# Self-attention scores: distance bias moved to ScalarE, and the VectorE bias, scale and row maximum fused

A Trainium2 kernel in raw Bass, reviewed for correctness before it was run.

## The reference

~~~python
import jax, jax.numpy as jnp
from jax import lax
import numpy as np
D_MODEL = 1024
BATCH = 1
SEQ = 256
DEPTH = 2
ATT_HEADS = 4
D_ATT = D_MODEL // 2
ATT_DV = D_ATT // ATT_HEADS
ATT_DK = ATT_DV // 2
CC_CH = D_MODEL // 4
CC_GROUPS = 4
CC_K = 31
SC_CH = D_MODEL // 4
SC_K = 3
D_MIX = D_ATT + CC_CH + SC_CH
Q_COLS = ATT_HEADS * 2 * ATT_DK
K_COLS = ATT_HEADS * 2 * ATT_DK
V_COLS = ATT_HEADS * ATT_DV
CC_COLS = 2 * CC_CH
SC_COLS = 3 * SC_CH
D_IN = Q_COLS + K_COLS + V_COLS + CC_COLS + SC_COLS
D_FF = ((8 * D_MODEL // 3 + 255) // 256) * 256
MEM_LEN = 256
XA_HEADS = 4
XA_HD = D_MODEL // XA_HEADS
Q_BLOCK = 128
EPS = 1e-6
kernel_name = "hymba_style_diffattn_conformer_shortconv_hybrid"
def rms_norm(x, g):
    xf = x.astype(jnp.float32)
    y = xf * lax.rsqrt(jnp.mean(xf * xf, axis=-1, keepdims=True) + EPS)
    return (y * g.astype(jnp.float32)).astype(x.dtype)
def layer_norm(x, g, b):
    xf = x.astype(jnp.float32)
    mu = jnp.mean(xf, axis=-1, keepdims=True)
    var = jnp.mean(jnp.square(xf - mu), axis=-1, keepdims=True)
    y = (xf - mu) * lax.rsqrt(var + EPS)
    return (y * g.astype(jnp.float32) + b.astype(jnp.float32)).astype(x.dtype)
def swiglu(h, w_gate, w_up, w_down):
    return (jax.nn.silu(h @ w_gate) * (h @ w_up)) @ w_down
def causal_depthwise_conv(u, w):
    k_w, c = w.shape
    return lax.conv_general_dilated(
        u, w[:, None, :].astype(u.dtype), window_strides=(1,), padding=[(k_w - 1, 0)],
        dimension_numbers=("NWC", "WIO", "NWC"), feature_group_count=c)
def diff_attention(q, k, v, lam, slopes):
    b, t = q.shape[0], q.shape[1]
    n_blocks = t // Q_BLOCK
    kpos = jnp.arange(t)
    scale = ATT_DK ** -0.5
    def block(i):
        start = i * Q_BLOCK
        qb = lax.dynamic_slice_in_dim(q, start, Q_BLOCK, axis=1)
        s = jnp.einsum("bqhcd,bkhcd->bhcqk", qb, k).astype(jnp.float32) * scale
        dist = (start + jnp.arange(Q_BLOCK))[:, None] - kpos[None, :]
        bias = -slopes[:, None, None] * dist.astype(jnp.float32)[None]
        s = jnp.where((dist >= 0)[None, None, None], s + bias[None, :, None], -jnp.inf)
        p = jax.nn.softmax(s, axis=-1)
        a = p[:, :, 0] - lam * p[:, :, 1]
        return jnp.einsum("bhqk,bkhd->bqhd", a.astype(v.dtype), v)
    out = lax.map(block, jnp.arange(n_blocks))
    return jnp.moveaxis(out, 0, 1).reshape(b, t, ATT_HEADS, ATT_DV)
def setup_inputs(seed: int = 0) -> dict:
    key = jax.random.key(seed)
    ks = iter(jax.random.split(key, 40))
    def nrm(shape, scale):
        return jax.random.normal(next(ks), shape, jnp.float32) * scale
    def gain(shape):
        return 1.0 + nrm(shape, 0.02)
    L, D, F = DEPTH, D_MODEL, D_FF
    return {
        "x": nrm((BATCH, SEQ, D), 1.0),
        "mem": nrm((BATCH, MEM_LEN, D), 1.0),
        "ffn1_norm": gain((L, D)),
        "ffn1_w_gate": nrm((L, D, F), D ** -0.5),
        "ffn1_w_up": nrm((L, D, F), D ** -0.5),
        "ffn1_w_down": nrm((L, F, D), F ** -0.5),
        "mix_norm": gain((L, D)),
        "w_in": nrm((L, D, D_IN), D ** -0.5),
        "lam_q1": nrm((L, ATT_DK), 0.1),
        "lam_k1": nrm((L, ATT_DK), 0.1),
        "lam_q2": nrm((L, ATT_DK), 0.1),
        "lam_k2": nrm((L, ATT_DK), 0.1),
        "diff_subln": gain((L, ATT_DV)),
        "cc_dw": nrm((L, CC_K, CC_CH), CC_K ** -0.5),
        "cc_dw_b": nrm((L, CC_CH), 0.01),
        "cc_ln_g": gain((L, CC_CH)),
        "cc_ln_b": nrm((L, CC_CH), 0.01),
        "sc_dw": nrm((L, SC_K, SC_CH), SC_K ** -0.5),
        "w_out": nrm((L, D_MIX, D), D_MIX ** -0.5),
        "xa_norm": gain((L, D)),
        "mem_norm": gain((L, D)),
        "xa_wq": nrm((L, D, XA_HEADS * XA_HD), D ** -0.5),
        "xa_wkv": nrm((L, D, 2 * XA_HEADS * XA_HD), D ** -0.5),
        "xa_wo": nrm((L, XA_HEADS * XA_HD, D), D ** -0.5),
        "ffn2_norm": gain((L, D)),
        "ffn2_w_gate": nrm((L, D, F), D ** -0.5),
        "ffn2_w_up": nrm((L, D, F), D ** -0.5),
        "ffn2_w_down": nrm((L, F, D), F ** -0.5),
        "final_norm": gain((D,)),
    }
def reference(x, mem, ffn1_norm, ffn1_w_gate, ffn1_w_up, ffn1_w_down, mix_norm, w_in,
              lam_q1, lam_k1, lam_q2, lam_k2, diff_subln, cc_dw, cc_dw_b, cc_ln_g, cc_ln_b,
              sc_dw, w_out, xa_norm, mem_norm, xa_wq, xa_wkv, xa_wo, ffn2_norm, ffn2_w_gate,
              ffn2_w_up, ffn2_w_down, final_norm):
    b, t, _ = x.shape
    slopes = 2.0 ** (-8.0 * jnp.arange(1, ATT_HEADS + 1, dtype=jnp.float32) / ATT_HEADS)
    for l in range(DEPTH):
        x = x + 0.5 * swiglu(rms_norm(x, ffn1_norm[l]), ffn1_w_gate[l], ffn1_w_up[l], ffn1_w_down[l])
        z = rms_norm(x, mix_norm[l]) @ w_in[l]
        zq, zk, zv, zc, zs = jnp.split(
            z, np.cumsum([Q_COLS, K_COLS, V_COLS, CC_COLS])[:].tolist(), axis=-1)
        lam_init = 0.8 - 0.6 * float(np.exp(-0.3 * l))
        lam = (jnp.exp(jnp.sum(lam_q1[l].astype(jnp.float32) * lam_k1[l].astype(jnp.float32)))
               - jnp.exp(jnp.sum(lam_q2[l].astype(jnp.float32) * lam_k2[l].astype(jnp.float32)))
               + lam_init)
        q = zq.reshape(b, t, ATT_HEADS, 2, ATT_DK)
        k = zk.reshape(b, t, ATT_HEADS, 2, ATT_DK)
        v = zv.reshape(b, t, ATT_HEADS, ATT_DV)
        o_att = diff_attention(q, k, v, lam, slopes)
        o_att = (rms_norm(o_att, diff_subln[l]) * (1.0 - lam_init)).reshape(b, t, D_ATT)
        ca, cg = jnp.split(zc, 2, axis=-1)
        u = ca * jax.nn.sigmoid(cg)
        u = causal_depthwise_conv(u, cc_dw[l]) + cc_dw_b[l]
        o_cc = jax.nn.silu(layer_norm(u, cc_ln_g[l], cc_ln_b[l]))
        gb, gc, hs = jnp.split(zs, 3, axis=-1)
        o_sc = gb * causal_depthwise_conv(gc * hs, sc_dw[l])
        x = x + jnp.concatenate([o_att, o_cc, o_sc], axis=-1) @ w_out[l]
        hq = (rms_norm(x, xa_norm[l]) @ xa_wq[l]).reshape(b, t, XA_HEADS, XA_HD)
        kv = rms_norm(mem, mem_norm[l]) @ xa_wkv[l]
        mk, mv = jnp.split(kv.reshape(b, MEM_LEN, 2, XA_HEADS, XA_HD), 2, axis=2)
        mk, mv = mk[:, :, 0], mv[:, :, 0]
        s = jnp.einsum("bqhd,bmhd->bhqm", hq, mk).astype(jnp.float32) * (XA_HD ** -0.5)
        p = jax.nn.softmax(s, axis=-1).astype(mv.dtype)
        o = jnp.einsum("bhqm,bmhd->bqhd", p, mv).reshape(b, t, XA_HEADS * XA_HD)
        x = x + o @ xa_wo[l]
        x = x + 0.5 * swiglu(rms_norm(x, ffn2_norm[l]), ffn2_w_gate[l], ffn2_w_up[l], ffn2_w_down[l])
    return rms_norm(x, final_norm)
_drawn_inputs = setup_inputs
def setup_inputs(seed=0):
    import zlib
    import numpy as np
    out = dict(_drawn_inputs(seed))
    spreads = {}
    factors = {'ffn1_norm': 3.739,
     'lam_q1': 3.103,
     'lam_k2': 2.801,
     'diff_subln': 4.854,
     'cc_dw_b': 7.347,
     'cc_ln_g': 6.607,
     'cc_ln_b': 8.0,
     'xa_norm': 8.0,
     'mem_norm': 8.0,
     'ffn2_norm': 6.05,
     'final_norm': 2.745}
    for name, (base, spread) in spreads.items():
        noise = np.random.default_rng([zlib.crc32(name.encode()), seed]).standard_normal(out[name].shape)
        drawn = base * np.exp(spread * noise) if base else spread * noise
        out[name] = __import__('jax').numpy.asarray(drawn.astype(out[name].dtype))
    for name, factor in factors.items():
        out[name] = (out[name] * factor).astype(out[name].dtype)
    return out
~~~

## The kernel before

This version passed the check below.

Parts that the change does not touch are left out, as marked.

~~~python
from contextlib import ExitStack
import concourse.bass as bass
from concourse import mybir
F32 = mybir.dt.float32
F32R = mybir.dt.float32r
BF16 = mybir.dt.bfloat16
ALU = mybir.AluOpType
ACT = mybir.ActivationFunctionType
AX_X = mybir.AxisListType.X
P = 128
EPS = 1e-6
NORMS = ("ffn1_norm", "mix_norm", "xa_norm", "ffn2_norm", "mem_norm")
D, T, L, F = 1024, 256, 2, 2816
HEADS, DK, DV = 4, 64, 128
CC, KC, KS = 256, 31, 3
XH, XD = 4, 256
KD = D // P
TT = T // P
N = 512
CF = P
STEPS = F // CF
LAST = STEPS - 1
BLOCK = 2048
RING = 3 * BLOCK
LOADS = 16
SLOTS_H = 4
OUT_ORDER = (3, 2, 0, 1)
AHEAD = 0
PIECES = ((0, 4),)
FFN_BLOCKS = 3 * STEPS
MIDDLE = 11 + 8 + 4 + 4 + 4
NB = 2 * FFN_BLOCKS + MIDDLE
NIN, NKV, NOUT, NQ, NO = 13, 8, 4, 6, 4
X_PARTS = ((0, 1), (1, 2), (2, 4), (4, 6), (6, 8))
# ... lines 35 to 64 left out
RING_BLOCKS = [((l,) + name, width) for l in range(L) for name, width in layer_blocks(l)]
INDEX = {name: i for i, (name, width) in enumerate(RING_BLOCKS)}
# ... lines 67 to 75 left out
PLACE, BEFORE = ring_places()
LINE = 64
SHIFT = 16
GROUP = 1024
RING_APART = RING + LINE * (RING // GROUP)
# ... lines 81 to 106 left out
PLACE_HI, PLACE_LO = places(hi_is_shifted), places(lo_is_shifted)
TRANSFERS = [2 if (name[1] == "q" and name[2] >= 4) or (name[1] == "in" and name[2] in (7, 8)) or (
# ... lines 109 to 111 left out
A_PAIR = (1, 0, 2, 3)
A_CC, A_SC, A_ATT = 0, 2, 4
C_GAIN = 0
C_SUB = C_GAIN + 8 * len(NORMS)
C_CCW = C_SUB + 1
C_CCB = C_CCW + 2 * KC
C_LNG = C_CCB + 2
C_LNB = C_LNG + 2
C_SCW = C_LNB + 2
C_LAM = C_SCW + 2 * KS
C_INIT = C_LAM + 4 * DK
C_REST = C_INIT + 1
NPAR = C_REST + 1
K_ID = 0
K_MEAN = K_ID + P
K_DIST = K_MEAN + P
NCONST = K_DIST + TT * T
MASKED = 1e30
# ... lines 130 to 139 left out
def hymba_kernel(nc, x_d, mem_d, memT_d, w_d, par_d, const_d, fin_d, out_d):
    ctx = ExitStack()
    with ctx:
        def sb(name, shape, dt=F32):
            return ctx.enter_context(nc.sbuf_tensor(name, shape, dt))
        def sem(name):
            return ctx.enter_context(nc.semaphore(name))
        def overlay(first, second):
            with nc.sbuf_tensor(*first) as early:
                pass
            return early, ctx.enter_context(nc.sbuf_tensor(*second))
        def signals(name, events):
            return Signals(sem(name), events)
        w_raw = sb("w_raw", [P, RING])
# ... lines 154 to 249 left out
        GG = ctx.enter_context(nc.psum_tensor("G", [P, 4, N], F32))
        G = [GG[:, i, :] for i in range(4)]
        DD = ctx.enter_context(nc.psum_tensor("D", [P, 4, N], F32))
        DB = [DD[:, i, :] for i in range(4)]
# ... lines 254 to 291 left out
        s_spread = sem("spread_root_ready")
        s_xcopy = sem("x_copied_from_psum")
        s_gu = sem("gate_up_scaled")
        s_silu = sem("silu_ready")
        s_h = sem("h_ready")
        s_hhi = sem("hT_hi_ready")
        s_hlo = sem("hT_lo_ready")
        s_piece = sem("last_piece_summed")
        s_sqr = sem("last_squares_ready")
        s_bias = sem("last_bias_ready")
        s_root = sem("last_root_ready")
        s_recip = sem("last_rinv_ready")
        s_gained = sem("x_times_final_gain")
        s_fin = [sem(f"final_ready{i}") for i in range(4)]
        s_mhi = sem("mem_hi_ready")
        s_mlo = sem("mem_lo_ready")
        conv_pe = signals("conv_pe", ["uT", "sT", "gbT", "mean", "var"])
        conv_act = signals("conv_act", ["sig", "uT", "gbc", "sT", "gbT", "sc0", "acchi", "schi", "sqhi", "std",
                                        "cchi"])
        conv_dve = signals("conv_dve", ["u", "gch", "sc", "acc", "acclo", "sq", "sclo", "sqlo", "norm", "cclo"])
        att_pe = signals("att_pe", "kT0 kT1 S0 S1 S2 aT0 pv0 aT1 pv1 aT2 pv2 oT0 oT1".split())
        att_act = signals("att_act", ("q0 q1 k kT v elam exp0 kv0 kv1 aT0 exp1 kv2 o0 sso0 kv3 aT1 exp2 on0 kv4 aT2 o1 kv5 "
                                      "oT0 oT1").split())
        att_dve = signals("att_dve", ("lam2 qlo0 qlo1 klo max0 biased1 max1 lam a0 kvlo0 kvlo1 max2 a1 kvlo2 a2 kvlo3 kvlo4 sso1 kvlo5 on1 "
                                      "oT0 oT1").split())
        att_pool = signals("att_pool", ["bias", "ro0", "ro1"])
        xa_pe = signals("xa_pe", "q0 S0 S1 pT0 pT1 pv0 S2 pv1 S3 pT2 pT3 pv2 pv3".split())
        xa_act = signals("xa_act", "hq0 hq1 exp0 exp1 hq2 pT0 hq3 pT1 oT0 oT1 exp2 exp3 pT2 pT3 oT2 oT3".split())
        xa_dve = signals("xa_dve", "hq0 hq1 max0 p0 max1 p1 pT0 hq2 hq3 pT1 oT0 max2 oT1 p2 max3 p3 pT2 pT3 oT2 oT3".split())
        SCALE = DK ** -0.5
        XSCALE = XD ** -0.5
        GROUPS = ((0, 0, 4), (1, 0, 2), (1, 2, 2))
        SLOPES = [2.0 ** (-8.0 * (h + 1) / HEADS) for h in range(HEADS)]
        def part(i):
            return slice(PLACE[i], PLACE[i] + RING_BLOCKS[i][1])
        def part_hi(i):
            return slice(PLACE_HI[i], PLACE_HI[i] + RING_BLOCKS[i][1])
        def part_lo(i):
            return slice(PLACE_LO[i], PLACE_LO[i] + RING_BLOCKS[i][1])
        def heads(l, stage):
            return [i for i, ((bl, bs, n), _) in enumerate(RING_BLOCKS)
                    if (bl, bs) == (l, stage) and (n in (0, 1, 2, 3) if stage in ("in", "q") else n[0] == "gu" and n[1] < 2)]
        def after_ffn(l, f):
            return heads(l, "in") if f == 0 else heads(l + 1, "ffn1") if l + 1 < L else []
        def last_of(l, stage):
            n = {"ffn1": ("last",), "ffn2": ("last",), "out": NOUT - 1, "o": NO - 1}[stage]
            return INDEX[l, stage, n]
        LAST_STAGES = ("ffn1", "out", "o", "ffn2")
        FACTORS = (0.5, 1.0, 1.0, 0.5)
        ENDS = ((0, 0, N), (0, N, D), (1, 0, N), (1, N, D))
# ... lines 342 to 351 left out
        def two_banks(l, f, c):
            return slice(0, 2) if last_stage(l, f"ffn{f + 1}") and c % 2 == 0 else slice(2, 4)
        def norms_by_token(q):
            return (0, 1, 2, None, None, 3, 4, None)[q] + 1
# ... lines 356 to 372 left out
        STAT_BANKS = (DB[1], DB[1], DB[3], DB[1])
        def channels(d):
            return DB[d // 2][:, d % 2 * T:(d % 2 + 1) * T]
        STORED = ((0, 0, N), (0, N, D), (1, 0, N), (1, N, D))
# ... lines 377 to 387 left out
        K_BANKS = (DD[:, 2:4, :], GG[:, 0:2, :])
        def pair(bank):
            return bank[:, :].rearrange("p (k t) -> p k t", k=2)
        HQ = (GG[:, 0:2, :], GG[:, 2:4, :], DD[:, 0:2, :], DD[:, 2:4, :])
        XA_S = G
        XA_PT = (G[2], G[3], G[0], G[1])
        XA_O = G
        S_BANKS = (DD[:, 0:2, :], GG[:, 0:2, :], GG[:, 2:4, :])
        Q_BANKS = (GG[:, 2:4, :], GG[:, 0:2, :])
        AT, PV = DB[0], DB[1]
        MEAN, VAR = G[2], G[3]
        block = ctx.enter_context(nc.Block())
        @block.sync
        def _(sp):
# ... lines 402 to 449 left out
            for i, ((l, stage, n), _) in enumerate(RING_BLOCKS):
# ... lines 451 to 453 left out
                if i == 11:
                    sp.dma_start(const[:, K_MEAN:K_DIST], const_d[:, K_MEAN:K_DIST]).then_inc(s_mean, 16)
                if (l, stage, n) == (0, "ffn1", ("down", 2)):
                    load_par(0)
                if (l, stage, n) == (0, "ffn1", ("down", 6)):
                    sp.dma_start(const[:, K_DIST:], const_d[:, K_DIST:]).then_inc(s_const, 16)
                if (l, stage, n) == (0, "ffn1", ("down", 4)):
                    sp.wait_ge(s_xT, KD)
# ... lines 462 to 476 left out
        def _(pool):
# ... lines 478 to 502 left out
            for l in range(L):
# ... lines 504 to 514 left out
                for t in range(TT):
                    last = nc.gpsimd.tensor_tensor(qslopes[:, t, :], slopes[:, :], rms[:, t:t + 1].to_broadcast([P, HEADS]),
                                                   ALU.mult)
                last.then_inc(att_pool.sem, att_pool.one("bias"))
                for t in range(TT):
                    squares = (att_act, att_dve)[t]
# ... lines 521 to 523 left out
                    rsqrt(ro[:, t, :], varo[:, t, :], varo[:, t, :], HEADS
                          ).then_inc(att_pool.sem, att_pool.one(f"ro{t}"))
                norm(l, 2)
        @block.scalar
        def _(act):
            A = nc.scalar.activation
# ... lines 530 to 536 left out
            def first_hi_part(ks):
                for k in ks:
                    act.wait_ge(s_xT, k + 1)
                    if k >= 4:
                        act.wait_ge(s_alo, k - 3)
                    A(a_hi[:, k, :], first_x(k), ACT.Copy, scale=gain(NORMS[0], k)).then_inc(s_ahi, 1)
            def norm_start(q):
                def high(j):
                    act.wait_ge(s_xup, 4 * (q - 1) + j + 1)
                    for k in (2 * j, 2 * j + 1):
                        A(a_hi[:, k, :], x[:, k, :], ACT.Copy, scale=gain(NORMS[q % 4], k)).then_inc(s_ahi, 1)
                def squares(j):
                    A(squared[j // 2][:, j % 2, :], x[:, 2 * j:2 * j + 2, :].rearrange("p k t -> p (k t)"), ACT.Square,
                      scale=(CC / D if spread(q) else 1 / D) ** 0.5).then_inc(s_sq, 1)
                high(0)
                high(1)
# ... lines 553 to 610 left out
            def spread_root(l, f):
                act.wait_ge(s_bc, 2 * l + f + 1)
                A(rinv_bc[:, :], DB[1][:, 0:T], ACT.Sqrt, bias=eps[:, 0:1]).then_inc(s_spread, 1)
            def broadcast(l, f):
                act.wait_ge(s_bc, 2 * l + f + 1)
                A(rinv_bc[:, :], DB[0][:, 0:T], ACT.Copy, scale=float(CC)).then_inc(s_rbc, 1)
            def memory_hi(l, k):
                act.wait_ge(s_mraw, 16 * l + 16)
                act.wait_ge(s_par, 16 * l + 16)
                A(m_hi[:, k, :], m_raw[:, k, :], ACT.Copy, scale=gain("mem_norm", k)).then_inc(s_mhi, 1)
            def memory_squares(t):
                act.drain()
# ... lines 623 to 666 left out
            def mixer(l):
                def q_hi(ch):
                    act.wait_ge(s_blk, INDEX[l, "in", 0] + 8 + ch)
                    A(qk_hi[:, 2 * ch:2 * ch + 2, :], Q_BANKS[ch][:, :, 0:T], ACT.Copy
                      ).then_inc(att_act.sem, att_act.one(f"q{ch}"))
                norm_start(4 * l + 1)
                split(l, "in", 4)
# ... lines 674 to 680 left out
                split(l, "in", 6)
                act.wait_ge(conv_pe.sem, conv_pe.at(l, "uT"))
                A(u_pad[:, :, KC - 1:], DB[0][:, :].rearrange("p (c t) -> p c t", c=2), ACT.Copy
                  ).then_inc(conv_act.sem, conv_act.one("uT"))
                if l == 0:
                    act.wait_ge(s_mbc, 1)
                    A(rmem_bc[:, :], DB[3][:, 0:T], ACT.Copy, scale=float(CC)).then_inc(s_mrbc, 1)
                split(l, "in", 7)
                act.wait_ge(s_blk, INDEX[l, "in", 0] + 6)
                for t in range(TT):
                    last = A(gbc[:, t, :], G[2 + t][:, :], ACT.Copy, scale=rinv[:, t:t + 1])
                last.then_inc(conv_act.sem, conv_act.one("gbc"))
                split(l, "in", 8)
                split(l, "in", 9)
                q_hi(0)
                act.wait_ge(conv_pe.sem, conv_pe.at(l, "sT"))
                A(s_pad[:, :, KS - 1:], DB[1][:, :].rearrange("p (c t) -> p c t", c=2), ACT.Copy
                  ).then_inc(conv_act.sem, conv_act.one("sT"))
                act.wait_ge(conv_pe.sem, conv_pe.at(l, "gbT"))
                A(gbT[:, :, :], DB[2][:, :].rearrange("p (c t) -> p c t", c=2), ACT.Copy
                  ).then_inc(conv_act.sem, conv_act.one("gbT"))
                act.drain()
                for c in range(2):
                    last = A(accs[:, c, :], s_pad[:, c, 0:T], ACT.Copy, scale=col(C_SCW + c * KS))
                last.then_inc(conv_act.sem, conv_act.one("sc0"))
                split(l, "in", 10)
                q_hi(1)
                split(l, "in", 11)
                split(l, "in", 12)
                act.wait_ge(s_blk, INDEX[l, "in", 0] + 11)
                for t in range(TT):
                    last = A(zqk[:, 1, t, :], G[2 + t][:, :], ACT.Copy, scale=rinv[:, t:t + 1])
                last.then_inc(att_act.sem, att_act.one("k"))
                split(l, "kv", 0)
                split(l, "kv", 1)
                for b in range(2):
                    act.wait_ge(att_pe.sem, att_pe.at(l, f"kT{b}"))
                    last = A(qk_hi[:, HEADS + 2 * b:HEADS + 2 * b + 2, :], pair(DB[1 + b]), ACT.Copy)
                last.then_inc(att_act.sem, att_act.one("kT"))
                act.wait_ge(s_blk, INDEX[l, "in", 0] + 13)
                for t in range(TT):
                    last = A(v_sb[:, t, :], G[t][:, :], ACT.Copy, scale=rinv[:, t:t + 1])
                last.then_inc(att_act.sem, att_act.one("v"))
                act.wait_ge(att_dve.sem, att_dve.at(l, "lam2"))
                A(elam[:, :], lam2[:, :], ACT.Exp).then_inc(att_act.sem, att_act.one("elam"))
                act.wait_ge(s_rmem, 1)
                def exp(g):
                    t, _, n = GROUPS[g]
                    W = P * (t + 1)
                    act.wait_ge(att_dve.sem, att_dve.at(l, f"max{g}"))
                    if g:
                        act.wait_ge(att_pe.sem, att_pe.at(l, f"aT{g - 1}"))
                    for c in range(2):
                        for i in range(n):
                            w = slice(i * W, (i + 1) * W)
                            at = slice(c * n + i, c * n + i + 1)
                            last = A(e_pair[:, c, w], s_groups[g][:, c, w], ACT.Exp, scale=qscale[:, t:t + 1], bias=nmx[:, g, at],
                                     accum_out=den[:, at])
                    last.then_inc(att_act.sem, att_act.one(f"exp{g}"))
                def aT_copy(g):
                    act.wait_ge(att_pe.sem, att_pe.at(l, f"aT{g}"))
                    A(probT[:, :, :], AT[:, :].rearrange("p (k t) -> p k t", k=4), ACT.Copy
                      ).then_inc(att_act.sem, att_act.one(f"aT{g}"))
                def o_copy(t):
                    act.wait_ge(att_pe.sem, att_pe.at(l, ("pv0", "pv2")[t]))
                    for h in range(HEADS):
                        last = A(o_sb[:, h, :], PV[:, h * DV:(h + 1) * DV], ACT.Copy, scale=rsum[:, t, h:h + 1])
                    last.then_inc(att_act.sem, att_act.one(f"o{t}"))
                def k_hi(i):
                    act.wait_ge(s_blk, INDEX[l, "kv", 0] + i + 1)
                    A(kx_hi[:, 2 * i:2 * i + 2, :], K_BANKS[i % 2][:, :, 0:T], ACT.Copy
                      ).then_inc(att_act.sem, att_act.one(f"kv{i}"))
                def v_hi(ch):
                    act.wait_ge(s_blk, INDEX[l, "kv", 0] + 2 * ch + 2)
                    for b in range(2):
                        last = A(vx_hi[:, b, (ch - 2) * N:(ch - 1) * N], kv_banks(ch)[b][:, :], ACT.Copy,
                                 scale=rmem[:, b:b + 1])
                    last.then_inc(att_act.sem, att_act.one(f"kv{ch + 2}"))
                split(l, "kv", 2)
                exp(0)
# ... lines 761 to 769 left out
                for h in range(HEADS):
                    last = A(on_sb[:, 0, h, :], o_sb[:, h, :], ACT.Square, accum_out=sso[:, 0, h:h + 1])
                last.then_inc(att_act.sem, att_act.one("sso0"))
                split(l, "kv", 5)
                k_hi(3)
# ... lines 775 to 778 left out
                split(l, "kv", 6)
                act.wait_ge(att_pool.sem, att_pool.at(l, "ro0"))
                for h in range(HEADS):
                    last = A(on_sb[:, 0, h, :], o_sb[:, h, :], ACT.Copy, scale=ro[:, 0, h:h + 1])
                last.then_inc(att_act.sem, att_act.one("on0"))
                split(l, "kv", 7)
                act.wait_ge(conv_dve.sem, conv_dve.at(l, "sc"))
# ... lines 786 to 790 left out
                split(l, "out", 0)
                act.wait_ge(conv_pe.sem, conv_pe.at(l, "var"))
                A(std[:, :], VAR[:, 0:T], ACT.Sqrt, bias=eps[:, 0:1]).then_inc(conv_act.sem, conv_act.one("std"))
                split(l, "out", 1)
                o_copy(1)
# ... lines 796 to 801 left out
                def o_hi(t):
                    act.wait_ge(att_pe.sem, att_pe.at(l, f"oT{t}"))
                    A(a_hi[:, A_ATT:, tok(t)], G[2 + t][:, :].rearrange("p (h t) -> p h t", h=HEADS), ACT.Copy,
                      scale=gsub[:, 0:1]).then_inc(att_act.sem, att_act.one(f"oT{t}"))
                split(l, "out", 2)
                o_hi(0)
# ... lines 808 to 813 left out
            def cross(l):
# ... lines 815 to 818 left out
                def hq_hi_part(h):
                    if h == 0:
                        act.wait_ge(xa_pe.sem, xa_pe.at(l, "q0"))
                    else:
                        act.wait_ge(s_blk, INDEX[l, "q", 0] + 3 + h)
                    A(hq_hi[:, 2 * h:2 * h + 2, :], HQ[h][:, :, 0:T], ACT.Copy).then_inc(xa_act.sem, xa_act.one(f"hq{h}"))
                def exp(h):
                    act.wait_ge(xa_dve.sem, xa_dve.at(l, f"max{h}"))
                    for t in range(TT):
                        last = A(e_sb[:, h % 2, t, :], s_sb[:, t, 0:T], ACT.Exp, bias=nmx[:, 0, 2 * (h % 2) + t:2 * (h % 2) + t + 1],
# ... lines 829 to 873 left out
            def scaled(i):
                t, lo, hi = STORED[i]
                act.wait_ge(s_recip, t + 1)
                act.wait_ge(s_gained, t + 1)
                A(y[:, t, lo:hi], y[:, t, lo:hi], ACT.Copy, scale=rinv[:, t:t + 1]).then_inc(s_fin[i], 1)
            for p, (t, lo, hi) in enumerate(ENDS):
                act.drain()
# ... lines 881 to 883 left out
                if p in (1, 3):
                    act.drain()
                    act.wait_ge(s_bias, t + 1)
                    A(froot[:, t:t + 1], ssf[:, p:p + 1], ACT.Sqrt, bias=fbias[:, t:t + 1]).then_inc(s_root, 1)
                if p == 2:
                    scaled(1)
# ... lines 890 to 894 left out
        def _(dve):
            V = nc.vector
# ... lines 897 to 906 left out
            def x_update(q, j):
# ... lines 908 to 911 left out
                xs = x[:, 2 * j:2 * j + 2, :]
                V.scalar_tensor_tensor(xs, pair(DB[j]), FACTORS[q % 4], xs, ALU.mult, ALU.add).then_inc(s_xup, 1)
            def norm_lo(q):
                low_part(q, 0)
# ... lines 916 to 923 left out
            def channel_squares(q):
# ... lines 925 to 929 left out
                if not spread(q):
                    V.tensor_tensor(channel_sum, v_sb[:, 1, 0:T], v_sb[:, 1, T:], ALU.add).then_inc(s_chsum, 1)
                    return
                V.tensor_tensor(spread_sum[:, 0, :], v_sb[:, 1, 0:T], v_sb[:, 1, T:], ALU.add)
# ... lines 934 to 1064 left out
            def mixer(l):
# ... lines 1066 to 1069 left out
                for i in range(2):
                    q, k = C_LAM + 2 * i * DK, C_LAM + (2 * i + 1) * DK
                    last = V.scalar_tensor_tensor(lamj[:, i, :], par[:, q:q + DK], 1.0, par[:, k:k + DK],
                                                  ALU.mult, ALU.mult, accum_out=lam2[:, i:i + 1])
                last.then_inc(att_dve.sem, att_dve.one("lam2"))
                V.tensor_scalar(gsub[:, :], col(C_SUB), col(C_REST), -1.0, ALU.mult, ALU.mult)
                split(l, "in", 5)
# ... lines 1077 to 1125 left out
                def q_lo(ch):
                    dve.wait_ge(att_act.sem, att_act.at(l, f"q{ch}"))
                    h = slice(2 * ch, 2 * ch + 2)
                    V.tensor_tensor(qk_lo[:, h, :], Q_BANKS[ch][:, :, 0:T], qk_hi[:, h, :].bitcast(F32), ALU.subtract)
                    dve.drain()
                    V.tensor_tensor(qk_lo[:, h, :], Q_BANKS[ch][:, :, T:], qk_lo[:, h, :].bitcast(F32), ALU.add
                                    ).then_inc(att_dve.sem, att_dve.one(f"qlo{ch}"))
                def k_lo():
                    dve.wait_ge(att_act.sem, att_act.at(l, "kT"))
                    for b in range(2):
                        h = slice(HEADS + 2 * b, HEADS + 2 * b + 2)
                        last = V.tensor_tensor(qk_lo[:, h, :], pair(DB[1 + b]), qk_hi[:, h, :].bitcast(F32), ALU.subtract)
                    last.then_inc(att_dve.sem, att_dve.one("klo"))
                q_lo(0)
                short_conv()
# ... lines 1141 to 1148 left out
                split(l, "kv", 1)
                def kx_lo_part(i):
                    dve.wait_ge(att_act.sem, att_act.at(l, f"kv{i}"))
                    k = slice(2 * i, 2 * i + 2)
                    V.tensor_tensor(kx_lo[:, k, :], K_BANKS[i % 2][:, :, 0:T], kx_hi[:, k, :].bitcast(F32), ALU.subtract)
                    dve.drain()
                    V.tensor_tensor(kx_lo[:, k, :], K_BANKS[i % 2][:, :, T:], kx_lo[:, k, :].bitcast(F32), ALU.add
                                    ).then_inc(att_dve.sem, att_dve.one(f"kvlo{i}"))
                def vx_lo_part(ch):
                    dve.wait_ge(att_act.sem, att_act.at(l, f"kv{ch + 2}"))
                    for b in range(2):
                        w = slice((ch - 2) * N, (ch - 1) * N)
                        last = V.scalar_tensor_tensor(vx_lo[:, b, w], kv_banks(ch)[b][:, :], rmem[:, b:b + 1],
                                                      vx_hi[:, b, w].bitcast(F32), ALU.mult, ALU.subtract)
                    last.then_inc(att_dve.sem, att_dve.one(f"kvlo{ch + 2}"))
                def scores(g):
                    t, h0, n = GROUPS[g]
                    W = P * (t + 1)
                    dve.wait_ge(att_pe.sem, att_pe.at(l, f"S{g}"))
                    if g == 0:
                        dve.wait_ge(att_pool.sem, att_pool.at(l, "bias"))
                    if (l, g) == (0, 0):
                        dve.wait_ge(s_const, 16)
                    dist = const[:, K_DIST + t * T:K_DIST + t * T + W].rearrange("p (c w) -> p c w", c=1
                                                                                 ).to_broadcast([P, 2, W])
                    for i in range(n):
                        w = slice(i * W, (i + 1) * W)
                        last = V.scalar_tensor_tensor(s_groups[g][:, :, w], dist, qslopes[:, t, h0 + i:h0 + i + 1],
                                                      S_BANKS[g][:, :, w], ALU.mult, ALU.add)
                    if g == 1:
                        last.then_inc(att_dve.sem, att_dve.one("biased1"))
                    dve.drain()
                    V.reduce_max(mx[:, 0:2 * n], s_groups[g].rearrange("p c (i w) -> p (c i) w", w=W), AX_X)
                    dve.drain()
                    V.tensor_scalar(nmx[:, g, 0:2 * n], mx[:, 0:2 * n], qscale[:, t:t + 1], -1.0, ALU.mult, ALU.mult
                                    ).then_inc(att_dve.sem, att_dve.one(f"max{g}"))
                def combine(g):
                    t, h0, n = GROUPS[g]
                    W = P * (t + 1)
                    dve.wait_ge(att_act.sem, att_act.at(l, f"exp{g}"))
                    V.reciprocal(rden[:, 0:n], den[:, n:2 * n])
                    V.reciprocal(rsum[:, t, h0:h0 + n], den[:, 0:n])
                    dve.drain()
                    V.scalar_tensor_tensor(rden[:, 0:n], rden[:, 0:n], lam[:, 0:1], den[:, 0:n], ALU.mult, ALU.mult)
                    dve.drain()
                    for i in range(n):
                        w = slice(i * W, (i + 1) * W)
                        last = V.scalar_tensor_tensor(e_pair[:, 0, w], e_pair[:, 1, w], rden[:, i:i + 1],
                                                      e_pair[:, 0, w], ALU.mult, ALU.subtract)
                    last.then_inc(att_dve.sem, att_dve.one(f"a{g}"))
                def o_squares(t):
                    dve.wait_ge(att_act.sem, att_act.at(l, f"o{t}"))
                    for h in range(HEADS):
                        last = V.scalar_tensor_tensor(on_sb[:, t, h, :], o_sb[:, h, :], 1.0, o_sb[:, h, :],
                                                      ALU.mult, ALU.mult, accum_out=sso[:, t, h:h + 1])
                    last.then_inc(att_dve.sem, att_dve.one(f"sso{t}"))
                def o_norm(t):
                    dve.wait_ge(att_pool.sem, att_pool.at(l, f"ro{t}"))
                    for h in range(HEADS):
                        last = V.tensor_scalar(on_sb[:, t, h, :], o_sb[:, h, :], ro[:, t, h:h + 1], None, ALU.mult)
                    last.then_inc(att_dve.sem, att_dve.one(f"on{t}"))
                scores(0)
                scores(1)
                dve.wait_ge(att_act.sem, att_act.at(l, "elam"))
                V.scalar_tensor_tensor(lam[:, :], elam[:, 0:1], col(C_INIT), elam[:, 1:2], ALU.add, ALU.subtract
                                       ).then_inc(att_dve.sem, att_dve.one("lam"))
                taps(range(26, 27))
                combine(0)
# ... lines 1217 to 1235 left out
                split(l, "kv", 6)
                dve.wait_ge(conv_pe.sem, conv_pe.at(l, "mean"))
                for c in range(2):
                    V.tensor_tensor(acc[:, c, :], acc[:, c, :], MEAN[:, 0:T], ALU.subtract)
# ... lines 1240 to 1267 left out
                def o_lo(t):
                    dve.wait_ge(att_act.sem, att_act.at(l, f"oT{t}"))
                    V.scalar_tensor_tensor(a_lo[:, A_ATT:, tok(t)], G[2 + t][:, :].rearrange("p (h t) -> p h t", h=HEADS),
                                           gsub[:, 0:1], a_hi[:, A_ATT:, tok(t)].bitcast(F32), ALU.mult, ALU.subtract
                                           ).then_inc(att_dve.sem, att_dve.one(f"oT{t}"))
                split(l, "out", 2)
                o_lo(0)
# ... lines 1275 to 1281 left out
            def cross(l):
# ... lines 1283 to 1293 left out
                def row_max(h):
# ... lines 1295 to 1299 left out
                    V.tensor_scalar(nmx[:, 0, 2 * (h % 2):2 * (h % 2) + 2], mx[:, 0:2], -1.0, None, ALU.mult
                                    ).then_inc(xa_dve.sem, xa_dve.one(f"max{h}"))
                def normalise(h):
                    dve.wait_ge(xa_act.sem, xa_act.at(l, f"exp{h}"))
# ... lines 1304 to 1364 left out
            def halves_bias(t):
                V.tensor_scalar(fbias[:, t:t + 1], ssf[:, 2 * t:2 * t + 1], EPS, None, ALU.add).then_inc(s_bias, 1)
            def gained_and_scaled(i):
                t, lo, hi = STORED[i]
# ... lines 1369 to 1388 left out
        def _(pe):
            M = nc.tensor.matmul
            TR = nc.tensor.transpose
# ... lines 1392 to 1528 left out
            def first_queries(l, q):
                for i in range(4):
# ... lines 1531 to 1533 left out
                    for h in range(2):
                        last = head_columns(a, whi, wlo, (2 * h, 2 * h + 1), G, range(2 * i, 2 * i + 2), N, ready=8 * q,
                                            low_first=h == 1)
                        if (i, h) == (3, 0):
                            last.then_inc(xa_pe.sem, xa_pe.one("q0"))
                    last.then_inc(s_blk, 1)
            def queries(l, h, between):
# ... lines 1541 to 1723 left out
            def mixer(l):
# ... lines 1725 to 1743 left out
                self_queries(1)
                pe.wait_ge(att_dve.sem, att_dve.at(l, "qlo0"))
                wide(l, "in", 9, a_hi, a_lo, G[2:4], range(4))
                wide(l, "in", 10, a_hi, a_lo, G[2:4], range(4, 8))
                pe.wait_ge(att_dve.sem, att_dve.at(l, "qlo1"))
                wide(l, "in", 11, a_hi, a_lo, G[0:2], range(4))
                pe.wait_ge(conv_act.sem, conv_act.at(l, "gbT"))
                pe.wait_ge(att_act.sem, att_act.at(l, "k"))
                transpose_pairs(lambda t, i: zqk[:, 1, t, i * P:(i + 1) * P], [DB[1], DB[2]], att_pe, ["kT0", "kT1"])
                wide(l, "in", 12, a_hi, a_lo, G[0:2], range(4, 8))
                PRODUCTS = ((qk_hi, qk_hi), (qk_hi, qk_lo), (qk_lo, qk_hi))
                def S(g):
                    t, h0, n = GROUPS[g]
                    W = P * (t + 1)
                    if g == 1:
                        pe.wait_ge(att_act.sem, att_act.at(l, "v"))
                    for i in range(n):
                        for m, (q, k) in enumerate(PRODUCTS):
                            for c in range(2):
                                r = slice(c * DK, (c + 1) * DK)
                                last = M(S_BANKS[g][:, c, i * W:(i + 1) * W], q[r, h0 + i, tok(t)], k[r, HEADS + h0 + i, 0:W],
                                         start=m == 0, stop=m == 2)
                    last.then_inc(att_pe.sem, att_pe.one(f"S{g}"))
                def aT(g):
                    t, _, n = GROUPS[g]
                    pe.wait_ge(att_dve.sem, att_dve.at(l, f"a{g}"))
                    for k in range(n * (t + 1)):
                        last = TR(AT[:, k * P:(k + 1) * P], e_pair[:, 0, k * P:(k + 1) * P], ident)
                    last.then_inc(att_pe.sem, att_pe.one(f"aT{g}"))
                def pv(g):
                    t, h0, n = GROUPS[g]
                    pe.wait_ge(att_act.sem, att_act.at(l, f"aT{g}"))
                    if g == 1:
                        pe.wait_ge(att_act.sem, att_act.at(l, "o0"))
                    for i in range(n):
                        d = slice((h0 + i) * DV, (h0 + i + 1) * DV)
                        for k in range(t + 1):
                            last = M(PV[:, d], probT[:, i * (t + 1) + k, :], v_sb[:, k, d], start=k == 0, stop=k == t)
                    last.then_inc(att_pe.sem, att_pe.one(f"pv{g}"))
                pe.wait_ge(att_dve.sem, att_dve.at(l, "klo"))
                S(0)
                S(1)
                S(2)
                pe.wait_ge(s_mlo, KD * (l + 1))
                def moment(event, k, bank):
                    pe.wait_ge(conv_dve.sem, conv_dve.at(l, {"mean": "acclo", "var": "sqlo"}[event]))
                    M(bank[:, 0:T], mean_r[:, :], a_hi[:, k, :], start=True, stop=False)
                    M(bank[:, 0:T], mean_r[:, :], a_lo[:, k, :], start=False, stop=True
                      ).then_inc(conv_pe.sem, conv_pe.one(event))
                BETWEEN = {5: lambda: moment("mean", A_ATT, MEAN), 6: lambda: moment("var", A_ATT + 2, VAR)}
                def kv(i):
                    if i == 1:
                        pe.wait_ge(att_dve.sem, att_dve.at(l, "biased1"))
                    if i in (2, 3, 4, 6):
                        pe.wait_ge(att_dve.sem, att_dve.at(l, f"kvlo{(0, 0, 0, 1, 2, 0, 3)[i]}"))
                    if (l, i) == (0, 0):
                        pe.wait_ge(s_mrbc, 1)
                    if i == 2:
                        at = INDEX[l, "kv", i]
                        head_columns(m, high_weights_of(at), w_lo[:, part_lo(at)], (0, 1), DB[2:4], range(KD), T, low=at
                                     ).then_inc(s_blk, 1)
                        return
                    if i < 4:
                        whi, wlo = weights(INDEX[l, "kv", i])
                        head_columns(m, whi, wlo, (0, 1), (DB[2:4], G[0:2])[i % 2], range(KD), T, low_first=i == 1
                                     ).then_inc(s_blk, 1)
                        return
                    wide(l, "kv", i, m_hi, m_lo, kv_banks(i // 2), range(4 * (i % 2), 4 * (i % 2) + 4),
                         between=BETWEEN.get(i), at_end=begin_out if i == 7 else None)
                def begin_out():
                    pe.wait_ge(conv_dve.sem, conv_dve.at(l, "sclo"))
                    pe.wait_ge(att_act.sem, att_act.at(l, "o1"))
                    whi, _ = weights(INDEX[l, "out", 0])
                    high_channel_products(0, a_hi, a_lo, whi, 0, 2 * A_PAIR[0], True)
# ... lines 1818 to 1834 left out
                def columns_free():
                    pe.wait_ge(att_dve.sem, att_dve.at(l, "kvlo4"))
                def o_transposes(t):
                    norms = (att_act, att_dve)[t]
# ... lines 1839 to 1846 left out
                out(1, between=lambda: o_transposes(1))
                pe.wait_ge(att_dve.sem, att_dve.at(l, "oT1"))
                out(2)
                k = 2 * A_PAIR[3]
                last_down(4 * l + 1, a_hi, a_lo, (k, k + 1))
            def cross(l):
                pe.wait_ge(att_dve.sem, att_dve.at(l, "kvlo5"))
                first_queries(l, 4 * l + 2)
                def S(h):
# ... lines 1856 to 1911 left out
def kernel(**inputs):
# ... lines 1913 to 1992 left out
    args = [nc.dram_tensor(k, v.shape, F32, kind="ExternalInput").ap() for k, v in arrays.items()]
    out = nc.dram_tensor("out_dram", (T, D), F32, kind="ExternalOutput").ap()
# ... lines 1995 to 1998 left out
~~~

## The change

VectorE's score step becomes shorter. ScalarE writes slope times distance into half 0 of each score buffer ahead of time. VectorE then adds the PSUM scores, multiplies by `qscale` and takes the row maximum in one `tensor_tensor_reduce` per head and component. The scores are stored already scaled, so the exponential needs only the negated maximum as its bias.

~~~diff
--- before.py
+++ after.py
@@ -309,11 +309,11 @@
         conv_act = signals("conv_act", ["sig", "uT", "gbc", "sT", "gbT", "sc0", "acchi", "schi", "sqhi", "std",
                                         "cchi"])
         conv_dve = signals("conv_dve", ["u", "gch", "sc", "acc", "acclo", "sq", "sclo", "sqlo", "norm", "cclo"])
         att_pe = signals("att_pe", "kT0 kT1 S0 S1 S2 aT0 pv0 aT1 pv1 aT2 pv2 oT0 oT1".split())
-        att_act = signals("att_act", ("q0 q1 k kT v elam exp0 kv0 kv1 aT0 exp1 kv2 o0 sso0 kv3 aT1 exp2 on0 kv4 aT2 o1 kv5 "
+        att_act = signals("att_act", ("q0 q1 k kT dist v elam exp0 kv0 kv1 aT0 exp1 kv2 o0 sso0 kv3 aT1 exp2 on0 kv4 aT2 o1 kv5 "
                                       "oT0 oT1").split())
-        att_dve = signals("att_dve", ("lam2 qlo0 qlo1 klo max0 biased1 max1 lam a0 kvlo0 kvlo1 max2 a1 kvlo2 a2 kvlo3 kvlo4 sso1 kvlo5 on1 "
+        att_dve = signals("att_dve", ("lam2 qlo0 qlo1 klo max0 max1 lam a0 kvlo0 kvlo1 max2 a1 kvlo2 a2 kvlo3 kvlo4 sso1 kvlo5 on1 "
                                       "oT0 oT1").split())
         att_pool = signals("att_pool", ["bias", "ro0", "ro1"])
         xa_pe = signals("xa_pe", "q0 S0 S1 pT0 pT1 pv0 S2 pv1 S3 pT2 pT3 pv2 pv3".split())
         xa_act = signals("xa_act", "hq0 hq1 exp0 exp1 hq2 pT0 hq3 pT1 oT0 oT1 exp2 exp3 pT2 pT3 oT2 oT3".split())
@@ -716,8 +716,18 @@
                 for b in range(2):
                     act.wait_ge(att_pe.sem, att_pe.at(l, f"kT{b}"))
                     last = A(qk_hi[:, HEADS + 2 * b:HEADS + 2 * b + 2, :], pair(DB[1 + b]), ACT.Copy)
                 last.then_inc(att_act.sem, att_act.one("kT"))
+                act.wait_ge(att_pool.sem, att_pool.at(l, "bias"))
+                if l == 0:
+                    act.wait_ge(s_const, 16)
+                act.wait_ge(conv_pe.sem, conv_pe.at(l, "gbT"))
+                for g, (t, h0, n) in enumerate(GROUPS):
+                    W = P * (t + 1)
+                    for i in range(n):
+                        last = A(s_groups[g][:, 0, i * W:(i + 1) * W], const[:, K_DIST + t * T:K_DIST + t * T + W], ACT.Copy,
+                                 scale=qslopes[:, t, h0 + i:h0 + i + 1])
+                last.then_inc(att_act.sem, att_act.one("dist"))
                 act.wait_ge(s_blk, INDEX[l, "in", 0] + 13)
                 for t in range(TT):
                     last = A(v_sb[:, t, :], G[t][:, :], ACT.Copy, scale=rinv[:, t:t + 1])
                 last.then_inc(att_act.sem, att_act.one("v"))
@@ -733,9 +743,9 @@
                     for c in range(2):
                         for i in range(n):
                             w = slice(i * W, (i + 1) * W)
                             at = slice(c * n + i, c * n + i + 1)
-                            last = A(e_pair[:, c, w], s_groups[g][:, c, w], ACT.Exp, scale=qscale[:, t:t + 1], bias=nmx[:, g, at],
+                            last = A(e_pair[:, c, w], s_groups[g][:, c, w], ACT.Exp, bias=nmx[:, g, at],
                                      accum_out=den[:, at])
                     last.then_inc(att_act.sem, att_act.one(f"exp{g}"))
                 def aT_copy(g):
                     act.wait_ge(att_pe.sem, att_pe.at(l, f"aT{g}"))
@@ -1166,22 +1176,17 @@
                     W = P * (t + 1)
                     dve.wait_ge(att_pe.sem, att_pe.at(l, f"S{g}"))
                     if g == 0:
                         dve.wait_ge(att_pool.sem, att_pool.at(l, "bias"))
-                    if (l, g) == (0, 0):
-                        dve.wait_ge(s_const, 16)
-                    dist = const[:, K_DIST + t * T:K_DIST + t * T + W].rearrange("p (c w) -> p c w", c=1
-                                                                                 ).to_broadcast([P, 2, W])
-                    for i in range(n):
-                        w = slice(i * W, (i + 1) * W)
-                        last = V.scalar_tensor_tensor(s_groups[g][:, :, w], dist, qslopes[:, t, h0 + i:h0 + i + 1],
-                                                      S_BANKS[g][:, :, w], ALU.mult, ALU.add)
-                    if g == 1:
-                        last.then_inc(att_dve.sem, att_dve.one("biased1"))
+                        dve.wait_ge(att_act.sem, att_act.at(l, "dist"))
+                    for c in (1, 0):
+                        for i in range(n):
+                            w = slice(i * W, (i + 1) * W)
+                            V.tensor_tensor_reduce(s_groups[g][:, c, w], S_BANKS[g][:, c, w], s_groups[g][:, 0, w],
+                                                   qscale[:, t:t + 1], -3.0e38, ALU.add, ALU.max,
+                                                   mx[:, c * n + i:c * n + i + 1])
                     dve.drain()
-                    V.reduce_max(mx[:, 0:2 * n], s_groups[g].rearrange("p c (i w) -> p (c i) w", w=W), AX_X)
-                    dve.drain()
-                    V.tensor_scalar(nmx[:, g, 0:2 * n], mx[:, 0:2 * n], qscale[:, t:t + 1], -1.0, ALU.mult, ALU.mult
+                    V.tensor_scalar(nmx[:, g, 0:2 * n], mx[:, 0:2 * n], -1.0, None, ALU.mult
                                     ).then_inc(att_dve.sem, att_dve.one(f"max{g}"))
                 def combine(g):
                     t, h0, n = GROUPS[g]
                     W = P * (t + 1)
@@ -1792,9 +1797,9 @@
                       ).then_inc(conv_pe.sem, conv_pe.one(event))
                 BETWEEN = {5: lambda: moment("mean", A_ATT, MEAN), 6: lambda: moment("var", A_ATT + 2, VAR)}
                 def kv(i):
                     if i == 1:
-                        pe.wait_ge(att_dve.sem, att_dve.at(l, "biased1"))
+                        pe.wait_ge(att_dve.sem, att_dve.at(l, "max1"))
                     if i in (2, 3, 4, 6):
                         pe.wait_ge(att_dve.sem, att_dve.at(l, f"kvlo{(0, 0, 0, 1, 2, 0, 3)[i]}"))
                     if (l, i) == (0, 0):
                         pe.wait_ge(s_mrbc, 1)
~~~

## The check

The check is the build for the chip, then a run in the instruction-level simulator with its race detector on. The run must end, and the outputs must be finite and agree with the reference within bounds. The ways it can end:

A. it passes
B. a data race: two accesses to the same memory (SBUF, PSUM or DRAM) that nothing orders, a PSUM bank conflict among them
C. a semaphore race: a wait that different increments can meet, or an increment or clear that is not ordered with a wait and can change what the wait sees
D. deadlock or hang: instructions wait on each other for ever, whether the build finds the cycle, the simulator stops, or the run times out
E. NaN or inf turns up in an output or on the way
F. wrong values: finite, but they differ from the reference by more than the check allows
G. a read of memory that was never written or still holds another tile's data, or an access out of bounds
H. the build refuses the kernel: no space, an operand or instruction that the hardware rules do not allow, or a check of the builder such as low-precision accumulation
I. the chip stops the program with an error

## The review, before the run

**Semaphore counts.** `att_act` gains `dist` between `kT` and `v`. ScalarE increments it exactly there: after the `kT` copies and before `v_sb`. `att_dve` loses `biased1`, its only increment is deleted, and its only visible waiter now names `max1`. Waits go by event name, so layer 1's values follow the list lengths. Safe.

**Deadlock.** Before `dist`, ScalarE waits for Pool's `bias`, `s_const` and `conv_pe` `gbT`.
- ScalarE already waited for `gbT` earlier, before copying `gbT`, so that wait is free.
- The distance DMA is queued during layer 0's first FFN.
- `bias` needs `rms`. Its token-wise counterpart `rinv` was already needed for `gbc` and `k`.
- PE reaches `S(0)` after `klo`, which needs `kT`, and `S(1)` after `v`. Neither needs a VectorE score first.
- VectorE's `scores(0)` waits for `S0`, `bias` and `dist`. No cycle is visible.

**PSUM reuse.** `kv(1)` writes `G[0:2]`, which is `S_BANKS[1]`. It now waits for `max1`, which is signalled after all reads of that bank, a drain and the negation. `kv(0)` uses `DB[2:4]`, while group 0 is read from `DD[:, 0:2]`. Group 2 in `G[2:4]` is still protected by later `kvlo` events, which come after `max2`. Safe.

**Score buffers.** ScalarE fills half 0 of all three groups. Group 0 has 4 × 128 columns and groups 1 and 2 have 2 × 256 each, so each half holds 512.
- VectorE waits once for `dist`, whose increment is on the last of the eight activations.
- Component 1 is computed first from half 0; component 0 then overwrites half 0 in place. The `(1, 0)` order is required and present.
- `exp(g)` waits for `max{g}`, so it reads finished scores.

**Earlier writes into possibly shared storage.** The definition of `s_groups` is not shown. Group 2 used to be written only in `scores(2)` and is now written right after `kT`. If it shared storage with group 0 or with a buffer VectorE still uses, this would race. Three separate `nmx[:, g]` rows and indexing by `g` suggest three buffers. The `gbT` wait suggests sharing with the token-major convolution input `gbc`. PE has finished reading that by `gbT`, and VectorE's `gch` read precedes `sT`. Sharing with `zqk` is covered by the `kT0`/`kT1` waits.

**`qslopes`, `qscale`, `const`.** ScalarE reads `qslopes` after `bias`. Pool's layer 1 rewrite comes after its wait on ScalarE's squares (`sso0`), hence after the layer 0 reads. `qscale` is read on VectorE after the kept `bias` wait.

**Same-engine hazards.** `mx` is now rewritten in `scores(1)` without a drain after `scores(0)`'s negation reads it. That is an in-order write after read, as is overwriting half 0. The read-after-write from `mx` into `nmx` keeps its `dve.drain()`. Each reduction writes its own column `c * n + i`, matching the exponential's `at`.

**Operands.** Each reduction has one PSUM tensor and one SBUF tensor, within the one-PSUM-input limit in the Trainium skill's "PSUM — Partial Sum Buffer". A `[P, 1]` `qscale` beside an immediate fits "VectorE: DVE Perf Modes", which describes both forms of scalar. Everything appears to be fp32.

**Numerics.** The old form was exp(qscale·s − qscale·max); the new one is exp(s′ − max′) with s′ = (S + bias)·qscale. These are equal up to rounding, since `qscale` is positive. With `MASKED` = 1e30, masked entries stay finite after the slope and scale factors. Every row has its diagonal, so the −3.0e38 start never survives. This assumes the scale applies to the sum and the maximum is taken after scaling, which the removal of `qscale` from both `nmx` and `exp` relies on.

**Least trusted place:** the `tensor_tensor_reduce` call with a pointer scale, then the hidden `s_groups` placement. Nothing visible contradicts either.

A 0.63, B 0.12, C 0.01, D 0.04, E 0.02, F 0.07, G 0.02, H 0.08, I 0.01

Forecast: A.

## The result

The version failed with a data race.

~~~text
RaceCondition: Single-core race (core 0)
WRITE(mx) without proper synchronization with prior op READ(mx) which is DVE instruction #269, but this WRITE is only synchronized with DVE instructions through #268.
Prior Instruction I-2903 : DVE TensorScalarPtr out=[dt.float32@nmx_set:[[24, 128], [1, 8]]] in=[dt.float32@mx_set:[[8, 128], [1, 8]], -1] op0=AluOpType.mult reverse0=False op1=AluOpType.bypass reverse1=False apply_transpose=False is_tensor_scalar_addr=False is_scalar_tensor_tensor=False is_tensor_tensor_scan=False negate_second_output=False  update:S[att_dve]++1
Current Instruction I-2905 : DVE TENSOR_TENSOR_REDUCE_ADD_MAX wait:S[att_pe]>=4 out=[dt.float32@zqk_set+512:[[2048, 128], [1, 256]], dt.float32@mx_set+2:[[8, 128], [1, 1]]] in=[dt.float32@G_set+512:[[2048, 128], [1, 256]], dt.float32@zqk_set:[[2048, 128], [1, 256]], -300000000000000000000000000000000000000, dt.float32@qscale_set+1:[[2, 128], [1, 1]]] isa_opcode=174 verify=True op_name=TENSOR_TENSOR_REDUCE_ADD_MAX rd1_en=True subdim=0 shape=CustomDveShape.TTSS imm2=0.0 row=1 perf_max=0 stateful=False 
~~~

## The repair

A later version passed the same check. Against the failing version:

~~~diff
--- before.py
+++ after.py
@@ -1177,21 +1177,21 @@
                     dve.wait_ge(att_pe.sem, att_pe.at(l, f"S{g}"))
                     if g == 0:
                         dve.wait_ge(att_pool.sem, att_pool.at(l, "bias"))
                         dve.wait_ge(att_act.sem, att_act.at(l, "dist"))
                     for c in (1, 0):
                         for i in range(n):
                             w = slice(i * W, (i + 1) * W)
                             V.tensor_tensor_reduce(s_groups[g][:, c, w], S_BANKS[g][:, c, w], s_groups[g][:, 0, w],
                                                    qscale[:, t:t + 1], -3.0e38, ALU.add, ALU.max,
-                                                   mx[:, c * n + i:c * n + i + 1])
+                                                   nmx[:, g, c * n + i:c * n + i + 1])
                     dve.drain()
-                    V.tensor_scalar(nmx[:, g, 0:2 * n], mx[:, 0:2 * n], -1.0, None, ALU.mult
+                    V.tensor_scalar(nmx[:, g, 0:2 * n], nmx[:, g, 0:2 * n], -1.0, None, ALU.mult
                                     ).then_inc(att_dve.sem, att_dve.one(f"max{g}"))
                 def combine(g):
                     t, h0, n = GROUPS[g]
                     W = P * (t + 1)
                     dve.wait_ge(att_act.sem, att_act.at(l, f"exp{g}"))
                     V.reciprocal(rden[:, 0:n], den[:, n:2 * n])
                     V.reciprocal(rsum[:, t, h0:h0 + n], den[:, 0:n])
                     dve.drain()
                     V.scalar_tensor_tensor(rden[:, 0:n], rden[:, 0:n], lam[:, 0:1], den[:, 0:n], ALU.mult, ALU.mult)
~~~

## Why

**The fault.** `mx` is one row of 8 columns that every group in `scores(g)` uses again. The change made the first instruction of the loop write it:

`V.tensor_tensor_reduce(s_groups[g][:, c, w], S_BANKS[g][:, c, w], s_groups[g][:, 0, w], ... mx[:, c * n + i:c * n + i + 1])`

The last instruction of the same function reads it:

`V.tensor_scalar(nmx[:, g, 0:2 * n], mx[:, 0:2 * n], -1.0, None, ALU.mult ...)`

`scores(0)` and `scores(1)` are called back to back. The negation that ends group 0 is therefore followed, with only the wait for `S1` between, by the first reduction of group 1. The only `dve.drain()` left in `scores` stands between reductions and negation, and none stands between one group's negation and the next group's reductions.

**The tool's operands fix the trip.**
- The earlier instruction reads eight columns of `mx` and writes eight of `nmx` at offset 0. That is 2·n with n = 4, so group 0.
- The later one writes `mx_set+2`. With c = 1, i = 0 and n = 2 the column is c·n + i = 2. Its `qscale_set+1` means t = 1, and `G_set+512` is the second bank of `GG[:, 0:2, :]`, which is component 1 of group 1.
- Its wait `S[att_pe]>=4` counts `kT0`, `kT1`, `S0`, `S1` in layer 0.

That wait orders the reduction behind PE's `S(1)`, which itself waits for ScalarE's `v` and not for VectorE's `max0`. So it says nothing about the negation. Hence "only synchronized with DVE instructions through #268", while the read is #269.

**Why the version before passed.** There, group 1 first ran `scalar_tensor_tensor` into `s_groups`, then `dve.drain()`, and only then `V.reduce_max(mx...)`. That drain also stood between group 0's read of `mx` and group 1's write. Fusing the bias, scale and maximum moved the write of `mx` ahead of it.

**Groups 1 and 2.** By the event order in `att_dve` (`a0` before `max2`), `combine(0)` lies between `scores(1)` and the write of group 2. It waits for `exp0` and holds two drains.

**The repair.** Both changed lines matter. The reductions now write `nmx[:, g, c * n + i:c * n + i + 1]`, and the negation works in place on `nmx[:, g, 0:2 * n]`. Group 0 uses offsets 0 to 7 and group 1 starts at offset 8, so the two adjacent instructions share no bytes. This cures the hazard by removing the reuse between groups. The kept drain still orders reductions before negation, and `exp(g)` still waits for `max{g}`. No drain is added back. The ScalarE `dist` block, the move from `biased1` to `max1` and the unscaled exponential are untouched and passed, so they were not at fault. A `dve.drain()` at the head of `scores` would be another candidate (not run).

**Not settled.** The in-place half 0 is also a same-engine write after read. For n = 2, reduction (c = 1, i = 0) reads a slice of half 0 that (c = 0, i = 0) overwrites two reductions later with no drain, and the repaired version passed. The checker's exact rule is not shown.

## On a chip

Harm on a chip is not shown and looks unlikely: the earlier read covers eight elements per partition, and the later write carries the maximum of a 256-element stream. The Trainium skill's "VectorE: DVE Perf Modes" measures stale data for same-engine reads after writes and gives no measurement for a write after a read between two instructions. So the checker's objection is certain, and the effect on silicon is an inference from the code.

## The review in hindsight

The review found the exact place and then dismissed it: "`mx` is now rewritten in `scores(1)` without a drain after `scores(0)`'s negation reads it. That is an in-order write after read". It assumed without a check that program order on VectorE satisfies the race detector.

The diff argued against that. The old body had two drains, one of which separated group 0's read of `mx` from group 1's write. The change left one, placed after the writes. `scores(0)` directly followed by `scores(1)` leaves only a wait between the two accesses, and that wait, for `S1`, does not trace back to the negation.

The same sentence treated the in-place half 0 the same way. There the accesses are at least two reductions apart, and the repaired version passed.

The "least trusted" place went to operand rules and the `s_groups` placement, and the repaired version kept both the pointer scale and that placement. B received 0.12 although the cause had been written down.

## What to carry to other kernels

When instructions are fused, list what each removed drain separated, including the scratch a previous call read last. For every small buffer reused across calls, look at the last reader of one call and the first writer of the next on the same engine. If no drain and no wait that traces back to the reader stands between them, the race detector can report a write after read. Giving each trip its own slice, as `nmx[:, g]` does, takes away the reuse between those trips without another drain; the read after write inside a trip and any later reuse of the slice still have to be checked.
